# A change to a kernel

A Trainium2 kernel in raw Bass. Each change is traced through the code before it is run; then its result is given, and at the end why.

## The inputs

From the reference program:

~~~python
D_MODEL = 2048
BATCH = 1
SEQ = 256
DEPTH = 1
PLE_DIM = 256
MIX_WIDTH = D_MODEL
LRU_WIDTH = MIX_WIDTH // 2
LRU_BLOCKS = 16
LRU_BLOCK_DIM = LRU_WIDTH // LRU_BLOCKS
CONV_WIDTH = 4
LRU_C = 8.0
HEAD_DIM = 64
N_HEADS = (MIX_WIDTH - LRU_WIDTH) // HEAD_DIM
N_KV = 4
HEADS_PER_KV = N_HEADS // N_KV
KV_W = N_KV * HEAD_DIM
CMP_LEN = 32
CMP_STRIDE = 16
CMP_HIDDEN = 256
SEL_BLOCK = 64
N_SELECT = 16
N_LOCAL_FORCED = 2
WINDOW = 512
Q_BLOCK = 128
SEL_Q_CHUNK = 32
N_BUCKETS = 32
MAX_DISTANCE = 128
D_FF = 4 * D_MODEL
NORM_EPS = 1e-6
NEG_INF = -1e30
FORCE_SCORE = 1e4
IN_SIZES = (LRU_WIDTH, LRU_WIDTH, N_HEADS * HEAD_DIM, KV_W, KV_W, KV_W, KV_W, KV_W, KV_W, 3 * N_HEADS)
IN_DIM = sum(IN_SIZES)
SPLIT_POINTS = tuple(int(v) for v in np.cumsum(IN_SIZES)[:-1])
DEPTH_2 = 2
N_EVEN = (DEPTH_2 + 1) // 2
N_ODD = DEPTH_2 // 2
SB_HEADS = 8
SB_HEAD_DIM = 128
SB_WIDTH = SB_HEADS * SB_HEAD_DIM
SB_BLOCK = 128
GLA_HEADS = 8
GLA_DK = 64
GLA_DV = 128
GLA_GATE_RANK = 16
def setup_inputs(seed=0):
    out = dict(first_inputs(seed))
    for name, value in second_inputs(seed + 1).items():
        if name != "x":
            out[name + "_2"] = value
    return out
def setup_inputs(seed=0):
    import zlib
    import numpy as np
    out = dict(_drawn_inputs(seed))
    spreads = {}
    factors = {'lru_ba': 8.0,
     'lru_bx': 8.0,
     'cmp_pe_k': 4.219,
     'b_gate_2': 2.683,
     'gla_norm_gain_2': 8.0,
     's5_lambda_re_2': 8.0,
     's5_b_re_2': 2.994,
     's5_b_im_2': 3.067,
     's5_c_re_2': 2.982,
     's5_c_im_2': 3.005}
    for name, (base, spread) in spreads.items():
        noise = np.random.default_rng([zlib.crc32(name.encode()), seed]).standard_normal(out[name].shape)
        drawn = base * np.exp(spread * noise) if base else spread * noise
        out[name] = __import__('jax').numpy.asarray(drawn.astype(out[name].dtype))
    for name, factor in factors.items():
        out[name] = (out[name] * factor).astype(out[name].dtype)
    return out
~~~

## The kernel

This version passes the check below. Parts that the changes do not touch are left out, as marked.

~~~python
import numpy as np
import math
from contextlib import ExitStack
import concourse.bass as bass
from concourse import mybir
F32 = mybir.dt.float32
FR = mybir.dt.float32r
ALU = mybir.AluOpType
ACT = mybir.ActivationFunctionType
AX = mybir.AxisListType
P = 128
T = 256
D = 2048
DT = D // P
HALF = 8
EPS = 1e-6
KB = 1024
LT = 8
NH, NG, HD = 16, 4, 64
NCMP = 15
# ... lines 21 to 42 left out
    at, table = 0, {}
# ... lines 44 to 52 left out
COL, NCOL = {}, 0
# ... lines 54 to 56 left out
def build(nc, plan, x_t, stream, columns, p_t, lru_w, onehot, rel_bias, toeplitz, sb_mask, gla_masks,
          gate_up, s5_b, s5_c, out):
    PH, NPAIRS = phases(plan)
    sems = {}
    ctx = ExitStack()
    def sem(name):
        if name not in sems:
            sems[name] = ctx.enter_context(nc.semaphore(name))
        return sems[name]
    BASE = 16640
    def at(name, kib, shape, dtype=F32):
        return nc.alloc_sbuf_tensor_at(name, shape, dtype, offset=BASE + int(kib * KB))
    res = at("res", 0, [P, DT, T])
    act = at("act", 16, [P, DT, 2 * T], FR)
    w_raw = at("w_raw", 48, [P, 4, HALF * P])
    w_hi = at("w_hi", 64, [P, 4, HALF * P], FR)
    w_lo = at("w_lo", 80, [P, 4, HALF * P], FR)
    low = at("low", 96, [P, 2, T])
    ev = at("ev", 98, [P, 2, T])
    fv = at("fv", 100, [P, 2, T])
    sg = at("sg", 102, [P, 2, T])
    rms = at("rms", 104, [P, T])
    ssum = at("ssum", 105, [P, T])
    rstd = at("rstd", 106, [P, T])
    cols = at("cols", 107, [P, NCOL])
    eps_col = at("eps_col", 110.5625, [P, 1])
    lru_c = at("lru_c", 110.59375, [P, LT])
# ... lines 84 to 88 left out
    neg_upper = at("neg_upper", 112.25, [P, P])
    A = 112.75
    z = at("z", A, [P, 49, T])
    lru_x = at("lru_x", A + 38, [P, LT, T])
# ... lines 93 to 99 stand in the diff
    rel = at("rel", A + 73.5, [33, NH])
    rel_rows = at("rel_rows", A + 76, [NH, 384])
    blk = at("blk", A + 78, [P, 2, 16, NG * NCMP])
    blk_s = at("blk_s", A + 46, [P, 2, 16, 2 * NG * NCMP], FR)
    hid = at("hid", A + 62, [P, 2, 2, NG * NCMP])
    k_cmp = at("k_cmp", A + 63, [P, NG * NCMP])
    v_cmp = at("v_cmp", A + 64, [NCMP, NG * HD])
# ... lines 107 to 113 left out
    stat = at("stat", A + 50, [P, 256])
# ... lines 115 to 117 left out
    sq = at("sq", A + 54, [P, DT, T])
    pj = at("pj", A, [P, DT, T])
    act_g = at("act_g", A + 54, [P, DT, 2 * T], FR)
# ... lines 121 to 165 left out
    def col(name, n=None):
        a, b = COL[name]
        return cols[:, a:b] if n is None else cols[:, a + n:a + n + 1]
    def gain2(layer, which):
        return lambda k: col("norms2", 64 * layer + 16 * which + k)
    bank = [ctx.enter_context(nc.psum_tensor(f"bank{w}", [P, 512], F32)) for w in range(2)]
# ... lines 172 to 190 left out
    acts = [n for n in ["in1", "out1", "mlp", "gate", "in2", "out2", "ffn0", "glu", "ffn1"]
            if n in ("mlp", "ffn0", "ffn1") and n in plan
            or n in ("in1", "out1") and "mix1" in plan or n == "gate" and "ple" in plan
            or n in ("in2", "out2") and "mix2" in plan or n == "glu" and "s5" in plan]
    ACTS = {n: k for k, n in enumerate(acts)}
    adds = [n for n in ["post1", "post_mlp", "gate", "post2", "post_ffn0", "post_s5", "post_ffn1"]
            if n in NORM or n == "gate" and "ple" in plan]
    ADDS = {n: DT * (k + 1) for k, n in enumerate(adds)}
    before = {"in1": 0, "mlp": ADDS.get("post1", 0), "gate": ADDS.get("post_mlp", 0),
              "in2": ADDS.get("gate", 0), "ffn0": ADDS.get("post2", 0), "s5": ADDS.get("post_ffn0", 0),
# ... lines 201 to 207 stand in the diff
    SQUARED, n_ = {}, 0
    for name_ in order:
        if not name_.startswith("post"):
            SQUARED[name_] = n_
            n_ += 8 if name_ in ("lru", "nsa") else DT
    YSQ = {name_: k * (2 * (DT - 1) + 1) for k, name_ in enumerate(POSTS)}
# ... lines 214 to 223 left out
    hi_ready, lo_ready = sem("hi_ready"), sem("lo_ready")
    halves_used, low_copied, drained = sem("halves_used"), sem("low_copied"), sem("drained")
    act_hi, act_ready = sem("act_hi"), sem("act_ready")
    squared, y_squares, sum_spread = sem("squared"), sem("y_squares"), sem("sum_spread")
    root_taken, rstd_ready, scaled = sem("root_taken"), sem("rstd_ready"), sem("scaled")
    res_added = sem("res_added")
# ... lines 230 to 241 stand in the diff
        return lambda k: (res_added, before[name] - DT + k + 1) if before[name] else x_piece(k)
    def split_pair(i, step, evacuate, last=False):
        step(i, 3)
# ... lines 245 to 251 left out
    def run_phase(eng, name, step, evacuate, unroll=False, behind=None, alone=False, skip=0, tail=None, quiet=0, lone=None):
        a, b = PH[name]
        first = a
        a += skip
        end = b == NPAIRS
        if behind:
            if quiet:
                if a == 0:
                    split_pair(0, step, evacuate)
                    a = 1
                with eng.Fori(a, first + quiet) as i:
                    split_pair(i, step, evacuate)
                a = first + quiet
            def with_more(i, w):
                if lone and i == b - 1:
                    if w == 0:
                        lone(i)
                        behind(2 * (i - first))
                    return
                (tail if tail and i == b - 1 else evacuate)(i, w)
                behind(2 * (i - first) + w)
            for i in range(a, b):
                split_pair(i, step, with_more, alone and i == b - 1)
            return
        if unroll:
            for i in range(a, b):
                split_pair(i, step, evacuate, i == NPAIRS - 1)
            return
        if a == 0:
            split_pair(0, step, evacuate)
            a = 1
        with eng.Fori(a, b - 1 if end or tail else b) as i:
            split_pair(i, step, evacuate)
        if end or tail:
            split_pair(b - 1, step, tail or evacuate, end)
    def window(t, tile, p0, l2):
        v = t[p0:p0 + 64, tile, :].rearrange("p (n l) -> p n l", l=16)
        lo_ = v[:, 0:NCMP, l2:16:2].rearrange("p n l -> p l n")
        hi_ = v[:, 1:NCMP + 1, l2:16:2].rearrange("p n l -> p l n")
# ... lines 291 to 293 left out
        return v[:, :, size // 2:size] if second else v[:, :, 0:size // 2]
    block = ctx.enter_context(nc.Block())
    @block.sync
# ... lines 297 to 304 stand in the diff
                sp_eng.wait_ge(lo_ready, 4 * i + (q - 3))
                load(i, q)
        sp_eng.wait_ge(lo_ready, 4 * g0)
        sp_eng.wait_ge(sem("k_mm"), 1)
        sp_eng.wait_ge(sem("c_done"), 8)
        for q in range(4):
            load(g0, q)
        with sp_eng.Fori(g0 + 1, NPAIRS) as i:
            for q in range(4):
                sp_eng.wait_ge(lo_ready, 4 * i + (q - 3))
                load(i, q)
        for k in range(0, DT, 4):
            sp_eng.wait_ge(res_added, ADDS[adds[-1]] - DT + k + 4)
            sp_eng.dma_start(out.rearrange("(k p) t -> p k t", p=P)[:, k:k + 4, :], res[:, k:k + 4, :]).then_inc(sem("stored"), 16)
        sp_eng.wait_ge(sem("stored"), 64)
# ... lines 320 to 333 stand in the diff
                s.wait_ge(halves_used, 4 * i + (q - 3))
            a(w_hi[:, q, :], w_raw[:, q, :], ACT.Copy).then_inc(hi_ready, 1)
        def copy_low(i, w, n=T, src=bank):
            s.wait_ge(halves_used, 4 * i + (2 * w + 2))
            a(low[:, w, 0:n], src[w][:, n:2 * n], ACT.Copy).then_inc(low_copied, 1)
# ... lines 339 to 341 left out
        def lone_low(i):
            s.wait_ge(halves_used, 4 * i + 4)
            a(low[:, 0, :], bank[0][:, T:2 * T], ACT.Copy).then_inc(low_copied, 2)
        def norm(name, src, kt, sq_t, width, ready):
            n = NORM[name]
            for k in range(kt if ready else 0):
                s.wait_ge(*ready(k))
                a(sq_t[:, k, :], src[:, k, :], ACT.Square).then_inc(squared, 1)
            s.wait_ge(sum_spread, n + 1)
            a(rms[:, :], m[5][:, 0:T], ACT.Sqrt, bias=eps_col[:, :], scale=1.0 / width).then_inc(root_taken, 1)
        def root(name):
            s.wait_ge(sum_spread, NORM[name] + 1)
            a(rms[:, :], m[5][:, 0:T], ACT.Sqrt, bias=eps_col[:, :], scale=1.0 / D).then_inc(root_taken, 1)
        def root_table():
            a(no_use[:, :], eps_col[:, :], ACT.Sqrt)
        def enter_stage(post, pre, gain):
# ... lines 358 to 360 left out
            for k in range(DT):
                s.wait_ge(res_added, before[pre] - DT + k + 1)
                a(act[:, k, 0:T], res[:, k, :], ACT.Copy, scale=gain(k)).then_inc(act_hi, 1)
                a(y[:, k, :], res[:, k, :], ACT.Square).then_inc(squared, 1)
            hi(first + 1, 0)
            hi(first + 1, 1)
            root(pre)
            hi(first + 1, 2)
        def act_high(name, src, ready):
            for k in range(DT):
                s.wait_ge(*ready(k))
# ... lines 372 to 399 stand in the diff
                    a(lru_r[:, j, :], m[j % 2][:, 0:T], ACT.Sigmoid, bias=col("lru_ba", j)).then_inc(sem("lru_sig"), 1)
                    a(lru_i[:, j, :], m[j % 2][:, T:2 * T], ACT.Sigmoid, bias=col("lru_bx", j)).then_inc(sem("lru_sig"), 1)
                if u == 28:
                    s.wait_ge(sem("lru_vec"), 1)
                    a(lru_a[:, :, :], lru_r[:, :, :], ACT.Exp).then_inc(sem("lru_act"), 1)
                if u == 29:
# ... lines 406 to 412 stand in the diff
                    s.wait_ge(sem("lru_vec"), 3)
# ... lines 414 to 421 stand in the diff
            for lo_c, hi_c, off in ((128, 384, 127), (0, 128, 255)):
                src = bass.AP(toeplitz.tensor, off, [[383, P], [384 * P, NH], [1, hi_c - lo_c]])
                s.dma_start(bias[:, :, lo_c:hi_c], src).then_inc(sem("bias_loaded"), 16)
            s.wait_ge(sem("lru_vec"), 13)
            for kv in range(2):
                s.wait_ge(sem("blk_pe"), kv + 1)
                a(blk_s[:, kv, :, 0:60], blk[:, kv, :, :], ACT.Copy).then_inc(sem("blk_hi"), 1)
            s.wait_ge(sem("tok_mm"), 1)
            for tb in range(2):
                a(v_tok[:, tb, :, :], m[2 + tb][:, :].rearrange("p (a f) -> p a f", a=2), ACT.Copy).then_inc(sem("tok_cp"), 1)
            s.wait_ge(sem("tok_mm"), 2)
            a(g_tok[:, :, :], m[4][:, 0:96].rearrange("p (b c) -> p b c", b=2), ACT.Copy).then_inc(sem("tok_cp"), 1)
            def cmp_low(i, w):
                copy_low(i, w, 60)
                s.wait_ge(drained, 2 * i + w + 1)
                a(hid[:, i - PH["cmp"][0], w, :], ev[:, w, 0:60], ACT.Gelu_apprx_tanh).then_inc(sem("hid_ready"), 1)
            run_phase(s, "cmp", hi, cmp_low, unroll=True)
            s.wait_ge(sem("cmp_mm"), 1)
            a(k_cmp[:, :], m[0][:, 0:60], ACT.Copy).then_inc(sem("cmp_cp"), 1)
            a(v_cmp[:, :], m[1][0:NCMP, 0:256], ACT.Copy).then_inc(sem("cmp_cp"), 1)
            for k in range(8):
                a(lru_n[:, k, :], z[:, k, :], ACT.Square).then_inc(squared, 1)
            s.wait_ge(sem("cmp_vec"), 3)
            a(p_cmp[:, :, :], p_cmp[:, :, :], ACT.Exp).then_inc(sem("cmp_exp"), 1)
# ... lines 446 to 455 left out
            def att_copy(hh):
                if hh % 2 == 0:
                    s.wait_ge(sem("pct_mm"), hh // 2 + 1)
                    a(pt_cmp[:, (hh // 2) % 2, :, :], m[5][0:NCMP, :].rearrange("n (h t) -> n h t", h=2),
                      ACT.Copy).then_inc(sem("pct_cp"), 1)
# ... lines 461 to 477 left out
            norm("nsa", z[:, 8:16, :], 8, z[:, 24:32, :], LT * P, lambda k: (sem("o_cp"), 8))
# ... lines 479 to 482 left out
        def up1_low(i, w, src=bank):
# ... lines 484 to 488 left out
        def up2_low(i, w, src=bank):
# ... lines 490 to 544 left out
        if "ple" in plan:
            i0, g0 = PH["proj"][0], PH["gate"][0]
# ... lines 547 to 680 left out
        if "s5" in plan:
            norm("s5", res, DT, u5_sq, D, stream_ready("s5"))
            g0 = PH["glu"][0]
# ... lines 684 to 703 left out
            def gelu(b, n):
# ... lines 705 to 707 left out
                for i in range(4):
                    for even in range(2):
                        q0 = 64 * (i % 2) + 32 * even
                        src = (five_a, five_c)[b][2 * n + i // 2][q0:q0 + 32, 0:(k1 - k0) * width].rearrange("p (k c) -> p k c", c=width)
                        if even:
                            first, end, src = 128 * b, 128 * b + 128, src[:, :, 0:64]
                        else:
                            first, end, src = (127, 256, src) if b else (1, 126, src[:, :, 1:64])
# ... lines 716 to 763 left out
    def _(v):
        e = nc.vector
        steps = [0]
        def chain(ins):
            steps[0] += 1
            ins.then_inc(sem("dve_chain"), 1)
            v.wait_ge(sem("dve_chain"), steps[0])
        def lo(i, q):
            v.wait_ge(hi_ready, 4 * i + (q + 1))
            e.tensor_tensor(w_lo[:, q, :], w_raw[:, q, :], w_hi[:, q, :].bitcast(F32), ALU.subtract).then_inc(lo_ready, 1)
        def drain(i, w, dst, n=T, src=bank):
            v.wait_ge(low_copied, 2 * i + (w + 1))
            e.tensor_tensor(dst, src[w][:, 0:n], low[:, w, 0:n], ALU.add).then_inc(drained, 1)
        def lone_drain(i, dst):
            v.wait_ge(low_copied, 2 * i + 2)
            e.tensor_tensor(dst, bank[0][:, 0:T], low[:, 0, :], ALU.add).then_inc(drained, 2)
            v.wait_ge(drained, 2 * i + 2)
        def square_last():
            e.tensor_tensor(sq[:, DT - 1, :], y[:, DT - 1, :], y[:, DT - 1, :], ALU.mult).then_inc(last_square, 1)
        def add_residual(post, gain, low_part=None, between=None):
            n, base = NORM[post], DT * POSTS.index(post)
            v.wait_ge(root_taken, n + 1)
            e.reciprocal(rstd[:, :], rms[:, :]).then_inc(rstd_ready, 1)
            v.wait_ge(rstd_ready, n + 1)
            def scale(k):
                e.scalar_tensor_tensor(y[:, k, :], y[:, k, :], gain(k), rstd[:, :], ALU.mult, ALU.mult).then_inc(y_scaled, 1)
            scale(0)
            for k in range(DT):
# ... lines 792 to 794 left out
                e.tensor_tensor(res[:, k, :], res[:, k, :], y[:, k, :], ALU.add).then_inc(res_added, 1)
# ... lines 796 to 802 left out
        def enter_stage(post, post_gain, pre, gain):
            first = PH[FIRST[pre]][0]
            lo(first, 3)
            def low_part(k):
                v.wait_ge(act_hi, DT * ACTS[pre] + k + 1)
                e.scalar_tensor_tensor(act[:, k, T:2 * T], res[:, k, :], gain(k), act[:, k, 0:T].bitcast(F32),
                                       ALU.mult, ALU.subtract).then_inc(act_ready, 1)
# ... lines 810 to 812 left out
            v.wait_ge(root_taken, NORM[pre] + 1)
            e.reciprocal(rms[:, :], rms[:, :]).then_inc(rstd_ready, 1)
            lo(first + 1, 2)
            v.wait_ge(rstd_ready, NORM[pre] + 1)
        def norm(name, src, kt, gain, dst):
            n = NORM[name]
            v.wait_ge(root_taken, n + 1)
            e.reciprocal(rstd[:, :], rms[:, :]).then_inc(rstd_ready, 1)
            v.wait_ge(rstd_ready, n + 1)
            for k in range(kt):
                e.scalar_tensor_tensor(dst[:, k, :], src[:, k, :], gain(k), rstd[:, :],
# ... lines 824 to 832 stand in the diff
            return evacuate
        def drain_last(i, dst, add=None):
            v.wait_ge(halves_used, 4 * i + 4)
            if add is None:
                e.tensor_copy(dst, bank[1][:, T:2 * T]).then_inc(low_copied, 1)
            else:
                e.tensor_tensor(dst, add, bank[1][:, T:2 * T], ALU.add).then_inc(low_copied, 1)
            v.wait_ge(low_copied, 2 * i + 2)
            e.tensor_tensor(dst, dst, bank[1][:, 0:T], ALU.add).then_inc(drained, 1)
            v.wait_ge(drained, 2 * i + 2)
        def store_tail(i, w):
            if w == 0:
                drain(i, w, y[:, DT - 2, :])
            else:
# ... lines 847 to 874 stand in the diff
                        v.wait_ge(sem("lru_conv"), 4 * j + s_)
                        c0 = COL["conv_w"][0] + 8 * (3 - s_) + j
                        e.scalar_tensor_tensor(lru_x[:, j, s_:T], z[:, j, 0:T - s_], cols[:, c0:c0 + 1], lru_x[:, j, s_:T],
                                               ALU.mult, ALU.add).then_inc(sem("lru_conv"), 1)
                if u == 27:
                    v.wait_ge(sem("lru_sig"), 16)
# ... lines 881 to 887 stand in the diff
                                e.tensor_copy(blk[64 * l2:64 * l2 + 64, 0, 8 * part:8 * part + 8, g * NCMP:(g + 1) * NCMP],
                                              src).then_inc(sem("blk_k"), 1)
                if u == 29:
                    v.wait_ge(sem("lru_act"), 1)
                    e.tensor_tensor(z[:, 0:LT, :], lru_a[:, :, :], lru_a[:, :, :], ALU.mult).then_inc(vec, 1)
                if u == 30:
                    v.wait_ge(sem("lru_act"), 2)
                    v.wait_ge(vec, 2)
                    e.scalar_tensor_tensor(z[:, 0:LT, :], z[:, 0:LT, :], 1.0, lru_r[:, :, :], ALU.add, ALU.mult).then_inc(vec, 1)
# ... lines 897 to 907 left out
                    for k in range(4 * (u - 34), 4 * (u - 34) + 4):
                        e.tensor_tensor_scan(lru_i[:, k, :], lru_a[:, k, :], lru_x[:, k, :], 0.0, ALU.mult, ALU.add).then_inc(vec, 1)
                if u == 36:
# ... lines 911 to 917 stand in the diff
                                ALU.subtract).then_inc(sem("blk_ready"), 1)
            run_phase(v, "cmp", lo, lambda i, w: drain(i, w, ev[:, w, 0:60], 60), unroll=True)
            v.wait_ge(sem("cmp_scores"), 1)
            pc = p_cmp[:, :, :]
            for h in range(2):
                chain(e.scalar_tensor_tensor(p_cmp[:, h:32:2, :], m[h][:, 0:240].rearrange("p (j n) -> p j n", n=NCMP), HD ** -0.5,
                                             bias_cmp[:, :, :, :].rearrange("p b h n -> p (b h) n")[:, h:32:2, :],
                                             ALU.mult, ALU.add))
            e.tensor_reduce(stat[:, 0:32], pc, AX.X, ALU.max).then_inc(sem("cmp_vec"), 1)
            v.wait_ge(sem("cmp_vec"), 1)
            e.tensor_tensor(pc, pc, stat[:, 0:32].unsqueeze(2).to_broadcast([P, 32, NCMP]), ALU.subtract).then_inc(sem("cmp_vec"), 2)
# ... lines 929 to 935 left out
            e.tensor_tensor(pc, pc, stat[:, 0:32].unsqueeze(2).to_broadcast([P, 32, NCMP]), ALU.mult).then_inc(sem("cmp_p"), 1)
            v.wait_ge(sem("bias_loaded"), 32)
            n_lru = NORM["lru"] + 1
            for it in range(NH + 1):
                b, o = it % 2, (it + 1) % 2
                if it < NH:
                    if it >= 2:
                        v.wait_ge(sem("pt_mm"), 2 * it - 2)
                    for at_ in range(2):
                        v.wait_ge(sem("s_mm"), 2 * it + at_ + 1)
                        e.scalar_tensor_tensor(s_att[:, b, at_, :], m[at_][:, 0:384], HD ** -0.5, bias[:, it, :], ALU.mult, ALU.add).then_inc(sem("s_bias"), 1)
                if it:
                    v.wait_ge(sem("att_exp"), it)
                    e.reciprocal(stat[:, 112 + 8 * o:116 + 8 * o], stat[:, 96 + 8 * o:100 + 8 * o]).then_inc(sem("att_inv"), 1)
                if it < NH:
                    v.wait_ge(sem("s_bias"), 2 * it + 2)
                    e.tensor_reduce(stat[:, 80 + 8 * b:82 + 8 * b], s_att[:, b, :, 0:128], AX.X, ALU.max).then_inc(sem("att_top"), 1)
                    e.tensor_reduce(stat[:, 82 + 8 * b:84 + 8 * b], s_att[:, b, :, 128:384], AX.X, ALU.max).then_inc(sem("att_top"), 1)
# ... lines 954 to 976 left out
        def up1(i, w, src=bank):
# ... lines 978 to 981 left out
        def up2(i, w, src=bank):
# ... lines 983 to 1106 left out
        if "ple" in plan:
            i0, g0 = PH["proj"][0], PH["gate"][0]
# ... lines 1109 to 1119 left out
            def gate(i, w, src=bank):
# ... lines 1121 to 1143 left out
        if "mix2" in plan:
# ... lines 1145 to 1229 left out
            for it in range(24):
                n = 2 if it % 3 == 2 else 4
                s0 = 4 * (it % 3)
# ... lines 1233 to 1252 left out
        if "s5" in plan:
# ... lines 1254 to 1284 left out
            def scan(h, c, step):
# ... lines 1286 to 1291 left out
                if step == 0:
                    ins = e.tensor_tensor(prod[:, h, :, :, :], lam[:, h, :, :, :],
                                          prev[:, :, g].unsqueeze(1).to_broadcast([P, 2, 2, 32]), ALU.mult)
                elif step == 1:
                    ins = e.tensor_tensor(now, now, prod[:, h, 0, :, :], ALU.add)
                else:
                    ins = e.tensor_tensor(now, now, prod[:, h, 1, ::-1, :], ALU.add)
# ... lines 1299 to 1327 left out
            def glu_tail(i, w):
                if w == 0:
                    glu(i, w)
                else:
                    drain_last(i, ev[:, 1, :])
                    v.wait_ge(gate_ready, GATES["glu"] + DT)
                    e.tensor_tensor(y[:, DT - 1, :], sg[:, 0, :], ev[:, 1, :], ALU.mult).then_inc(sem("glu_y"), 1)
# ... lines 1335 to 1341 left out
    def _(g):
# ... lines 1343 to 1352 left out
        def act_low(name, src, tiles_=range(DT)):
            for k in tiles_:
                g.wait_ge(act_hi, DT * ACTS[name] + k + 1)
                e.tensor_tensor(act[:, k, T:2 * T], src(k), act[:, k, 0:T].bitcast(F32), ALU.subtract).then_inc(act_ready, 1)
        def s5_zero():
            g.wait_ge(act_ready, DT * (ACTS["ffn0"] + 1))
            e.memset(bl_dia[:, :, :, :], 0.0).then_inc(sem("b_zero"), 1)
        def square_sum(name, begin, ready):
            g.wait_ge(sum_spread, NORM[name])
            e.memset(ssum[:, :], 0.0).then_inc(y_squares, 1)
            for k in range(DT - 1):
                i, w = k // 2, k % 2
                begin(i, w)
                g.wait_ge(*ready(i, w))
# ... lines 1367 to 1376 stand in the diff
            square_sum("post1", lambda i, w: None, lambda i, w: (drained, 2 * i + (2 * PH["out1"][0] + w + 1)))
        def feed_forward(layer, name, paired):
            for (s_, gr, n, up, down, f0, y0) in GROUPS:
                if s_ != layer:
                    continue
                def f_low(tile, w):
                    g.wait_ge(f_hi, f0 + 1 + tile)
                    e.tensor_tensor(ffn[:, tile, T:2 * T], fv[:, w, :], ffn[:, tile, 0:T].bitcast(F32), ALU.subtract).then_inc(f_ready, 1)
# ... lines 1385 to 1393 left out
                def accumulate(i, w):
                    g.wait_ge(drained, 2 * i + (2 * PH[down][0] + w + 1))
                    e.tensor_tensor(y[:, 2 * i + w, :], y[:, 2 * i + w, :], ev[:, w, :], ALU.add).then_inc(y_acc, 1)
                if name == "ffn0" and gr == 2:
                    g.wait_ge(halves_used, 4 * PH[down][0])
# ... lines 1399 to 1407 left out
        if "ple" in plan:
# ... lines 1409 to 1411 left out
            for k in range(DT - 1):
                g.wait_ge(squared, SQUARED["in2"] + k + 1)
                g.wait_ge(sem("in2_sum"), k + 1)
                e.tensor_tensor(ssum[:, :], ssum[:, :], y[:, k, :], ALU.add).then_inc(sem("in2_sum"), 1)
        if "mix2" in plan:
            e.memset(one_row[:, :], 1.0).then_inc(sem("one_row"), 1)
            g.wait_ge(sem("gla_cum"), 4)
            for l in range(LEVELS):
# ... lines 1420 to 1426 left out
                e.tensor_tensor(dv[:, :, half:size], cv[:, :, half:size], mid, ALU.subtract).then_inc(sem("lv_sub"), 1)
            g.wait_ge(sem("gn_si"), 1)
            def gate(k):
# ... lines 1430 to 1445 left out
            square_sum("post2", lambda i, w: None, lambda i, w: (drained, 2 * i + (2 * PH["out2"][0] + w + 1)))
        if "ffn0" in plan:
            feed_forward("ffn0", "ffn0", True)
        if "s5" in plan:
            g.wait_ge(res_added, before["s5"])
# ... lines 1451 to 1454 left out
            act_low("glu", lambda k: y5[:, k, :])
            square_sum("post_s5", lambda i, w: None, lambda i, w: (sem("glu_y"), 2 * i + (w + 1)))
        if "ffn1" in plan:
            feed_forward("ffn1", "ffn1", True)
    @block.tensor
    def _(pe):
# ... lines 1461 to 1467 stand in the diff
            for h in range(2):
                q = 2 * w + h
                pe.wait_ge(lo_ready, 4 * i + (q + 1))
                for k in range(hk):
                    wt = slice(k * P, (k + 1) * P)
                    if tile_ready:
                        pe.wait_ge(*tile_ready(h * hk + k))
                    mm(bank[w][:, 0:2 * n], w_hi[:, q, wt], x(h * hk + k, 0, 2 * n), start=(h == 0 and k == 0), stop=False)
                for k in range(hk):
                    wt = slice(k * P, (k + 1) * P)
                    last = mm(bank[w][:, n:2 * n], w_lo[:, q, wt], x(h * hk + k, 0, n), start=False,
                              stop=(h == 1 and k == hk - 1))
                last.then_inc(halves_used, 3 if lone and h else 1)
        def first_pair(pre, act=act, squares=True):
            i = PH[FIRST[pre]][0]
            def add_square(k):
                pe.wait_ge(squared, SQUARED[pre] + k + 1)
                last = mm(m[5][:, 0:T], ones[:, :], y[:, k, :], start=(k == 0), stop=(k == DT - 1))
# ... lines 1486 to 1492 stand in the diff
                    pe.wait_ge(act_ready, DT * ACTS[pre] + k + 1)
                    for w in range(2):
                        mm(m[w][:, :], w_hi[:, 2 * w + h, wt], act[:, k, :], start=(k == 0), stop=False)
                    for w in range(2):
                        last = mm(m[w][:, T:2 * T], w_lo[:, 2 * w + h, wt], act[:, k, 0:T], start=False, stop=(k == DT - 1))
                    if k8 == HALF - 1:
                        last.then_inc(halves_used, 1 + 2 * h)
                    if k and squares:
                        add_square(k - 1)
            if squares:
                add_square(DT - 1)
# ... lines 1504 to 1530 stand in the diff
                for w in range(2):
                    if lone and i == end - 1:
                        if w == 0:
                            unit(i, w, x, kt, lone=True)
                            behind(2 * (i - start))
                    else:
                        unit(i, w, x, kt)
                        behind(2 * (i - start) + w)
        x_act = lambda k, a_, b_: act[:, k, a_:b_]
# ... lines 1540 to 1557 left out
        def norm(name, squares=None, kt=DT):
            if squares is None:
                pe.wait_ge(y_squares, YSQ[name] + 2 * (DT - 1) + 1)
                mm(m[5][:, 0:T], ones[:, :], ssum[:, :], start=True, stop=False)
                pe.wait_ge(last_square, POSTS.index(name) + 1)
                mm(m[5][:, 0:T], ones[:, :], sq[:, DT - 1, :], start=False, stop=True).then_inc(sum_spread, 1)
                return
            for k in range(kt):
                pe.wait_ge(squared, SQUARED[name] + k + 1)
                last = mm(m[5][:, 0:T], ones[:, :], squares[:, k, :], start=(k == 0), stop=(k == kt - 1))
            last.then_inc(sum_spread, 1)
# ... lines 1569 to 1588 stand in the diff
                    pe.wait_ge(sem("lru_sig"), 2 * (j - 1))
                for wx in range(2):
                    for h in range(2):
# ... lines 1592 to 1599 stand in the diff
                        last = nc.tensor.transpose(m[2 + tb][:, 256 * at_ + 128 * f:256 * at_ + 128 * f + 128],
                                                   z[:, tile + f, 128 * tb:128 * tb + 128], ident[:, :])
            last.then_inc(sem("tok_mm"), 1)
# ... lines 1603 to 1711 left out
            gemm("gate", lambda k, a_, b_: act_g[:, k, a_:b_], 16, act_tile("gate"), entered="gate")
# ... lines 1713 to 1917 left out
        at = table[name][0] * 4
# ... lines 1919 to 1940 left out
        put("gate", tiles(w["gate"]))
# ... lines 1942 to 1970 left out
def kernel(plan=PLAN, **inputs):
# ... lines 1972 to 1985 left out
    cols = np.zeros((P, NCOL), np.float32)
# ... lines 1987 to 1997 left out
    put("lru_lambda", by_tile(a["lru_lambda"][0]))
# ... lines 1999 to 2011 left out
    lru = np.stack([a["lru_wa"][0], a["lru_wx"][0]]).reshape(2, LT, 2, HD, HD).transpose(2, 3, 0, 1, 4).reshape(P, 2, LT, HD)
# ... lines 2013 to 2030 left out
    build(nc, plan, out=out, **args)
    r = run(nc, [arrays], core_ids=[0])
    return np.ascontiguousarray(r.results[0]["out"].T)[None]
~~~

## The check

Each version is built for the chip and then run in the instruction-level simulator with its race detector on. The run must end, and the outputs must be finite and agree with the reference within bounds. A version can fail by a data race, a semaphore race, a deadlock, NaN or inf, wrong values, a read of memory that it has not written, or a refusal by the build. The simulator fills memory that was never written with NaN and refuses most reads of bytes that still belong to an earlier tile.

## Change 1, to the kernel above

~~~diff
--- before.py
+++ after.py
@@ -93,7 +93,8 @@
     lru_r = at("lru_r", A + 46, [P, LT, T])
     lru_i = at("lru_i", A + 54, [P, LT, T])
     lru_a = at("lru_a", A + 62, [P, LT, T])
-    lru_wt = at("lru_wt", A + 70, [P, 2, LT, HD])
+    lru_wt = at("lru_wt", A + 86, [P, 2, LT, HD])
+    lam8 = at("lam8", A + 90, [P, 64])
     bias_cmp = at("bias_cmp", A + 74, [P, 2, NH, NCMP])
     fwd_hot = at("fwd_hot", A + 70, [33, 511])
     rev_hot = at("rev_hot", A + 72, [33, 384])
@@ -201,7 +202,7 @@
               "ffn1": ADDS.get("post_s5", 0)}
     SCALED, n_ = {}, 0
     for name_ in order:
-        if name_ in ("in1", "lru", "nsa", "s5"):
+        if name_ in ("lru", "nsa", "s5"):
             SCALED[name_] = n_
             n_ += 8 if name_ in ("lru", "nsa") else DT
     POSTS = [n for n in order if n.startswith("post")]
@@ -230,12 +231,12 @@
     f_val, f_hi, f_ready, y_acc = sem("f_val"), sem("f_hi"), sem("f_ready"), sem("y_acc")
     gate_ready = sem("gate_ready")
     y_scaled, last_square = sem("y_scaled"), sem("last_square")
-    FIRST = {"gate": "gate", "mlp": "up1_0", "ffn0": "up2_0_0", "ffn1": "up2_1_0"}
+    FIRST = {"in1": "in1", "gate": "gate", "mlp": "up1_0", "ffn0": "up2_0_0", "ffn1": "up2_1_0"}
     LAST_GROUP = {"mlp": FF1_GROUPS - 1, "ffn0": len(FF2_GROUPS) - 1, "ffn1": len(FF2_GROUPS) - 1}
     scan_step = [sem(f"scan_step{h}") for h in range(2)]
     consts, setup = sem("consts"), sem("setup")
     PRIME = 2
-    NCONST = 16 * (5 if "mix1" in plan else 2)
+    NEARLY = 32 if "mix1" in plan else 0
     def x_piece(k):
         return sem(f"x_loaded{k // 4}"), 16
     def stream_ready(name):
@@ -297,8 +298,11 @@
     def _(sp_eng):
         def load(i, q):
             sp_eng.dma_start(w_raw[:, q, :], stream[4 * i + q, :, :]).then_inc(half_loaded[q], 16)
-        for q in range(4):
+        for q in (0, 2, 1, 3):
             load(0, q)
+        sp_eng.dma_start(cols[:, 16:NCOL], columns[:, 16:NCOL]).then_inc(consts, 16)
+        sp_eng.dma_start(neg_upper[:, :], sb_mask[:, 384:512]).then_inc(consts, 16)
+        sp_eng.dma_start(lru_wt[:, :, :, :], lru_w).then_inc(sem("lru_loaded"), 16)
         g0 = PH["glu"][0]
         with sp_eng.Fori(1, g0) as i:
             for q in range(4):
@@ -320,14 +324,14 @@
     @block.scalar
     def _(s):
         a = nc.scalar.activation
+        if "mix1" in plan:
+            s.dma_start(fwd_hot[:, :], onehot[:, 0:511]).then_inc(sem("hots"), 16)
+            s.dma_start(rel[0:32, :], rel_bias).then_inc(sem("hots"), 16)
+        s.dma_start(cols[:, 0:16], columns[:, 0:16]).then_inc(sem("first_gain"), 16)
         for k in range(0, DT, 4):
             s.dma_start(res[:, k:k + 4, :], x_t.rearrange("(k p) t -> p k t", p=P)[:, k:k + 4, :]).then_inc(x_piece(k)[0], 16)
-        s.dma_start(cols[:, :], columns).then_inc(consts, 16)
-        s.dma_start(neg_upper[:, :], sb_mask[:, 384:512]).then_inc(consts, 16)
         if "mix1" in plan:
-            s.dma_start(fwd_hot[:, :], onehot[:, 0:511]).then_inc(consts, 16)
-            s.dma_start(rev_hot[:, :], onehot[:, 511:895]).then_inc(consts, 16)
-            s.dma_start(rel[0:32, :], rel_bias).then_inc(consts, 16)
+            s.dma_start(rev_hot[:, :], onehot[:, 511:895]).then_inc(sem("rev_hot"), 16)
         def hi(i, q):
             s.wait_ge(half_loaded[q], 16 * (i + 1))
             if not (isinstance(i, int) and i == 0):
@@ -372,28 +376,43 @@
                 a(act[:, k, 0:T], src[:, k, :], ACT.Copy).then_inc(act_hi, 1)
         def scaled_ready(name, first=0):
             return lambda k: (scaled, SCALED[name] + k + 1)
-        for q in range(3):
-            hi(0, q)
         s.wait_ge(setup, 5)
-        s.wait_ge(consts, NCONST)
+        root_table()
+        hi(0, 0)
+        hi(0, 2)
         if "mix1" in plan:
+            s.wait_ge(sem("first_gain"), 16)
+            for k in range(DT):
+                if k == 4:
+                    hi(0, 1)
+                if k == 6:
+                    hi(0, 3)
+                s.wait_ge(*x_piece(k))
+                a(act[:, k, 0:T], res[:, k, :], ACT.Copy, scale=col("norm_mix_pre", k)).then_inc(act_hi, 1)
+                a(y[:, k, :], res[:, k, :], ACT.Square).then_inc(squared, 1)
+            hi(1, 0)
+            hi(1, 1)
+            root("in1")
+            hi(1, 2)
+            for w in range(2):
+                copy_low(0, w, src=m)
             s.wait_ge(sem("setup_mm"), 1)
-            a(rel_rows[:, :], m[0][0:NH, 0:384], ACT.Copy).then_inc(sem("setup_cp"), 1)
-            a(bias_cmp[:, :, :, :].rearrange("p b h n -> p b n h"),
-              m[1][:, 0:480].rearrange("p (b n h) -> p b n h", b=2, n=NCMP), ACT.Copy).then_inc(sem("setup_cp"), 1)
-            s.wait_ge(sem("setup_cp"), 2)
+            a(rel_rows[:, :], m[2][0:NH, 0:384], ACT.Copy).then_inc(sem("setup_cp"), 1)
+            for b in range(2):
+                j0 = 8 * NH * (1 - b)
+                a(bias_cmp[:, b, :, :].rearrange("p h n -> p n h"),
+                  m[3][:, j0:j0 + NCMP * NH].rearrange("p (n h) -> p n h", n=NCMP), ACT.Copy).then_inc(sem("setup_cp"), 1)
+            s.wait_ge(sem("setup_cp"), 1)
             s.dma_start(toeplitz, rel_rows[:, :].unsqueeze(1).to_broadcast([NH, P, 384])).then_inc(sem("toep_out"), 16)
-            s.dma_start(lru_wt[:, :, :, :], lru_w).then_inc(sem("lru_loaded"), 16)
-            s.wait_ge(sem("lam_neg"), 1)
-            a(stat[:, 24:32], stat[:, 8:16], ACT.Exp).then_inc(sem("lam_exp"), 1)
-            norm("in1", res, DT, sq, D, stream_ready("in1"))
-            act_high("in1", sq, scaled_ready("in1"))
             def value_blocks(g):
                 for l2 in range(2):
                     for part, src in enumerate(window(z, 26 + g // 2, 64 * (g % 2), l2)):
                         a(blk[64 * l2:64 * l2 + 64, 1, 8 * part:8 * part + 8, g * NCMP:(g + 1) * NCMP],
                           src, ACT.Copy).then_inc(sem("blk_v"), 1)
             def lru_behind(u):
+                if u == 17:
+                    s.wait_ge(sem("lam_neg"), 1)
+                    a(lam8[:, 24:32], lam8[:, 8:16], ACT.Exp).then_inc(sem("lam_exp"), 1)
                 j = u - 19
                 if 0 <= j < LT:
                     s.wait_ge(sem("lru_mm"), j + 1)
@@ -406,7 +425,7 @@
                     s.wait_ge(sem("lru_act"), 1)
                     a(lru_r[:, :, :], lru_r[:, :, :], ACT.Tanh, scale=-1.0).then_inc(sem("lru_act"), 1)
                 if u in (30, 31):
-                    s.wait_ge(drained, 28)
+                    s.wait_ge(sem("in1_z"), 28)
                     value_blocks(2 * (u - 30))
                     value_blocks(2 * (u - 30) + 1)
                 if u == 32:
@@ -414,8 +433,8 @@
                     a(lru_r[:, :, :], z[:, 0:LT, :], ACT.Sqrt).then_inc(sem("lru_act"), 1)
                 if u == 33:
                     a(z[:, LT:2 * LT, :], z[:, LT:2 * LT, :], ACT.Gelu_apprx_tanh).then_inc(sem("lru_act"), 1)
-            run_phase(s, "in1", hi, copy_low, behind=lru_behind, quiet=LT, lone=lone_low)
-            s.wait_ge(drained, 37)
+            run_phase(s, "in1", hi, copy_low, behind=lru_behind, skip=1, quiet=LT, lone=lone_low)
+            s.wait_ge(sem("in1_z"), 37)
             a(z[0:48, 36, :], z[0:48, 36, :], ACT.Sigmoid).then_inc(sem("gate_sig"), 1)
             s.wait_ge(halves_used, 4 * PH["in1"][1])
             s.wait_ge(sem("toep_out"), 16)
@@ -824,9 +843,12 @@
                                        ALU.mult, ALU.mult).then_inc(scaled, 1)
         e.memset(rel[32:33, :], NEG).then_inc(setup, 1)
         v.wait_ge(setup, 5)
-        v.wait_ge(consts, NCONST)
-        for q in range(3):
-            lo(0, q)
+        def first_lo(n):
+            q = (0, 2, 1, 3)[n]
+            v.wait_ge(hi_ready, n + 1)
+            e.tensor_tensor(w_lo[:, q, :], w_raw[:, q, :], w_hi[:, q, :].bitcast(F32), ALU.subtract).then_inc(lo_ready, 1)
+        for n in range(2):
+            first_lo(n)
         def store(name, dst, first=0):
             def evacuate(i, w):
                 drain(i, w, dst[:, 2 * (i - PH[name][0]) + w, :])
@@ -847,28 +869,59 @@
                 drain_last(i, y[:, DT - 1, :])
                 square_last()
         if "mix1" in plan:
-            c8 = lambda n: stat[:, 8 * n:8 * n + 8]
-            chain(e.tensor_scalar(c8(0), col("lru_lambda"), -1.0, None, ALU.mult))
-            chain(e.tensor_tensor(c8(1), c8(0), col("lru_lambda"), ALU.min))
-            e.tensor_scalar(c8(2), c8(0), 0.0, None, ALU.max).then_inc(sem("lam_neg"), 1)
-            v.wait_ge(sem("lam_exp"), 1)
-            chain(e.tensor_scalar(c8(4), c8(3), 2.0, None, ALU.add))
-            chain(e.reciprocal(c8(5), c8(4)))
-            chain(e.tensor_tensor(c8(4), c8(3), c8(5), ALU.mult))
-            chain(e.tensor_tensor(c8(5), c8(4), c8(4), ALU.mult))
-            chain(e.tensor_scalar(c8(6), c8(5), 1.0 / 17, 1.0 / 15, ALU.mult, ALU.add))
-            for k in (13, 11, 9, 7, 5, 3, 1):
-                chain(e.tensor_tensor(c8(6), c8(6), c8(5), ALU.mult))
-                chain(e.tensor_scalar(c8(6), c8(6), 1.0 / k, None, ALU.add))
-            chain(e.tensor_tensor(c8(6), c8(6), c8(4), ALU.mult))
-            chain(e.scalar_tensor_tensor(c8(6), c8(6), 2.0, c8(2), ALU.mult, ALU.add))
-            chain(e.tensor_scalar(lru_c[:, :], c8(6), -8.0, None, ALU.mult))
-            norm("in1", res, DT, lambda k: col("norm_mix_pre", k), sq)
+            v.wait_ge(sem("first_gain"), 16)
+            for k in range(DT):
+                if k in (5, 7):
+                    first_lo((k - 1) // 2)
+                v.wait_ge(act_hi, k + 1)
+                e.scalar_tensor_tensor(act[:, k, T:2 * T], res[:, k, :], col("norm_mix_pre", k), act[:, k, 0:T].bitcast(F32),
+                                       ALU.mult, ALU.subtract).then_inc(act_ready, 1)
+            lo(1, 0)
+            lo(1, 1)
+            v.wait_ge(root_taken, 1)
+            e.reciprocal(rms[:, :], rms[:, :]).then_inc(rstd_ready, 1)
+            lo(1, 2)
+            v.wait_ge(rstd_ready, 1)
+            def scaled_in1(i, w, src=bank):
+                drain(i, w, ev[:, w, :], src=src)
+                v.wait_ge(drained, 2 * i + (w + 1))
+                e.tensor_tensor(z[:, 2 * i + w, :], ev[:, w, :], rms[:, :], ALU.mult).then_inc(sem("in1_z"), 1)
+            def lone_in1(i):
+                lone_drain(i, ev[:, 0, :])
+                e.tensor_tensor(z[:, 36, :], ev[:, 0, :], rms[:, :], ALU.mult).then_inc(sem("in1_z"), 1)
+            for w in range(2):
+                scaled_in1(0, w, m)
+            c8 = lambda n: lam8[:, 8 * n:8 * n + 8]
+            def decay(part):
+                if part == 0:
+                    v.wait_ge(consts, NEARLY)
+                    chain(e.tensor_scalar(c8(0), col("lru_lambda"), -1.0, None, ALU.mult))
+                    chain(e.tensor_tensor(c8(1), c8(0), col("lru_lambda"), ALU.min))
+                    e.tensor_scalar(c8(2), c8(0), 0.0, None, ALU.max).then_inc(sem("lam_neg"), 1)
+                if part == 1:
+                    v.wait_ge(sem("lam_exp"), 1)
+                    chain(e.tensor_scalar(c8(4), c8(3), 2.0, None, ALU.add))
+                    chain(e.reciprocal(c8(5), c8(4)))
+                    chain(e.tensor_tensor(c8(4), c8(3), c8(5), ALU.mult))
+                    chain(e.tensor_tensor(c8(5), c8(4), c8(4), ALU.mult))
+                    chain(e.tensor_scalar(c8(6), c8(5), 1.0 / 17, 1.0 / 15, ALU.mult, ALU.add))
+                if part in (2, 3):
+                    for k in ((13, 11, 9, 7), (5, 3, 1))[part - 2]:
+                        chain(e.tensor_tensor(c8(6), c8(6), c8(5), ALU.mult))
+                        chain(e.tensor_scalar(c8(6), c8(6), 1.0 / k, None, ALU.add))
+                if part == 3:
+                    chain(e.tensor_tensor(c8(6), c8(6), c8(4), ALU.mult))
+                    chain(e.scalar_tensor_tensor(c8(6), c8(6), 2.0, c8(2), ALU.mult, ALU.add))
+                    chain(e.tensor_scalar(lru_c[:, :], c8(6), -8.0, None, ALU.mult))
             vec = sem("lru_vec")
             def lru_behind(u):
+                if u == 16:
+                    decay(0)
+                if 24 <= u < 27:
+                    decay(u - 23)
                 j = u - 16
                 if 0 <= j < LT:
-                    v.wait_ge(drained, j + 1)
+                    v.wait_ge(sem("in1_z"), j + 1)
                     e.tensor_scalar(lru_x[:, j, :], z[:, j, :], cols[:, COL["conv_w"][0] + 24 + j:COL["conv_w"][0] + 25 + j],
                                     col("conv_b", j), ALU.mult, ALU.add).then_inc(sem("lru_conv"), 1)
                     for s_ in (1, 2, 3):
@@ -881,7 +934,7 @@
                     e.tensor_tensor(lru_r[:, :, :], lru_r[:, :, :], lru_c[:, :].unsqueeze(2).to_broadcast([P, LT, T]),
                                     ALU.mult).then_inc(vec, 1)
                 if u == 28:
-                    v.wait_ge(drained, 26)
+                    v.wait_ge(sem("in1_z"), 26)
                     for g in range(NG):
                         for l2 in range(2):
                             for part, src in enumerate(window(z, 24 + g // 2, 64 * (g % 2), l2)):
@@ -911,7 +964,7 @@
                     v.wait_ge(sem("lru_act"), 4)
                     v.wait_ge(vec, 12)
                     e.tensor_tensor(z[:, 0:LT, :], lru_i[:, :, :], z[:, LT:2 * LT, :], ALU.mult).then_inc(vec, 1)
-            run_phase(v, "in1", lo, store("in1", z), behind=lru_behind, quiet=LT, lone=lambda i: lone_drain(i, z[:, 36, :]))
+            run_phase(v, "in1", lo, scaled_in1, behind=lru_behind, skip=1, quiet=LT, lone=lone_in1)
             for kv in range(2):
                 v.wait_ge(sem("blk_hi"), kv + 1)
                 e.tensor_tensor(blk_s[:, kv, :, 60:120], blk[:, kv, :, :], blk_s[:, kv, :, 0:60].bitcast(F32),
@@ -1367,10 +1420,7 @@
                 e.tensor_tensor(sq[:, k, :], y[:, k, :], y[:, k, :], ALU.mult).then_inc(y_squares, 1)
                 g.wait_ge(y_squares, YSQ[name] + 2 * k + 2)
                 e.tensor_tensor(ssum[:, :], ssum[:, :], sq[:, k, :], ALU.add).then_inc(y_squares, 1)
-        for k in range(0, DT, 4):
-            g.wait_ge(*x_piece(k))
         if "mix1" in plan:
-            act_low("in1", lambda k: sq[:, k, :])
             g.wait_ge(sem("lru_sig"), 16)
             e.tensor_tensor(lru_x[:, :, :], lru_x[:, :, :], lru_i[:, :, :], ALU.mult).then_inc(sem("lru_ix"), 1)
             act_low("out1", lambda k: lru_n[:, k, :] if k < 8 else z[:, 16 + k, :])
@@ -1461,7 +1511,8 @@
         mm = nc.tensor.matmul
         def unit(i, w, x, kt, n=T, tile_ready=None, two_back=False, lone=False):
             if two_back:
-                pe.wait_ge(drained, 2 * (i - 1) + (w - 1))
+                if i > 1:
+                    pe.wait_ge(drained, 2 * (i - 1) + (w - 1))
             elif not (isinstance(i, int) and i == 0):
                 pe.wait_ge(drained, 2 * i + (w - 1))
             hk = kt // 2
@@ -1486,7 +1537,7 @@
                 if k == DT - 1:
                     last.then_inc(sum_spread, 1)
             for h in range(2):
-                pe.wait_ge(lo_ready, 4 * i + 3 + h)
+                pe.wait_ge(lo_ready, 4 * i + (2 + 2 * h if pre == "in1" else 3 + h))
                 for k8 in range(HALF):
                     k = HALF * h + k8
                     wt = slice(k8 * P, k8 * P + P)
@@ -1504,27 +1555,23 @@
         def gemm(name, x, kt, tile_ready, behind=None, entered=None, after_first=None, quiet=None, lone=False):
             start, end = PH[name]
             if entered:
-                if entered == "gate":
-                    first_pair(entered, act_g, False)
-                else:
-                    first_pair(entered)
+                first_pair(entered, act_g if entered == "gate" else act, entered != "gate")
                 for w in range(2):
                     unit(start + 1, w, x, kt, two_back=True)
-                with pe.Fori(start + 2, end) as i:
-                    for w in range(2):
-                        unit(i, w, x, kt)
-                return
-            unit(start, 0, x, kt, tile_ready=tile_ready)
-            if after_first:
-                after_first()
-            if behind and not quiet:
-                behind(0)
-            unit(start, 1, x, kt)
-            if behind and not quiet:
-                behind(1)
-            looped = end if not behind else start + (quiet or 1)
-            if looped > start + 1:
-                with pe.Fori(start + 1, looped) as i:
+                begin = start + 2
+            else:
+                unit(start, 0, x, kt, tile_ready=tile_ready)
+                if after_first:
+                    after_first()
+                if behind and not quiet:
+                    behind(0)
+                unit(start, 1, x, kt)
+                if behind and not quiet:
+                    behind(1)
+                begin = start + 1
+            looped = end if not behind else start + quiet if quiet else begin
+            if looped > begin:
+                with pe.Fori(begin, looped) as i:
                     for w in range(2):
                         unit(i, w, x, kt)
             for i in range(looped, end):
@@ -1569,20 +1616,19 @@
         def act_tile(name):
             return lambda k: (act_ready, DT * ACTS[name] + k + 1)
         pe.wait_ge(setup, 5)
-        pe.wait_ge(consts, NCONST)
         if "mix1" in plan:
-            mm(m[0][0:NH, 0:384], rel[:, :], rev_hot[:, :], start=True, stop=True)
-            for b in range(2):
-                for n in range(NCMP):
-                    s0 = 224 + 128 * b - 16 * n
-                    last = mm(m[1][:, (b * NCMP + n) * NH:(b * NCMP + n + 1) * NH], fwd_hot[:, s0:s0 + 128], rel[:, :], start=True, stop=True)
-            last.then_inc(sem("setup_mm"), 1)
-            norm("in1", sq)
+            pe.wait_ge(sem("hots"), 32)
+            for n in range(NCMP + 8):
+                s0 = 352 - 16 * n
+                mm(m[3][:, n * NH:(n + 1) * NH], fwd_hot[:, s0:s0 + 128], rel[:, :], start=True, stop=True)
+            pe.wait_ge(sem("rev_hot"), 16)
+            mm(m[2][0:NH, 0:384], rel[:, :], rev_hot[:, :], start=True, stop=True).then_inc(sem("setup_mm"), 1)
             def lru_gates(u):
                 j = u - 18
                 if not 0 <= j < LT:
                     return
                 if j == 0:
+                    pe.wait_ge(consts, NEARLY)
                     pe.wait_ge(sem("lru_loaded"), 16)
                 pe.wait_ge(sem("lru_conv"), 4 * j + 4)
                 if j >= 2:
@@ -1592,8 +1638,8 @@
                         pr = slice(64 * h, 64 * h + 64)
                         last = mm(m[j % 2][pr, wx * T:(wx + 1) * T], lru_wt[pr, wx, j, :], lru_x[pr, j, :], start=True, stop=True)
                 last.then_inc(sem("lru_mm"), 1)
-            gemm("in1", x_act, 16, act_tile("in1"), behind=lru_gates, quiet=LT, lone=True)
-            pe.wait_ge(drained, 2 * PH["in1"][1])
+            gemm("in1", x_act, 16, act_tile("in1"), behind=lru_gates, entered="in1", quiet=LT, lone=True)
+            pe.wait_ge(sem("in1_z"), 37)
             for tb in range(2):
                 for at_, tile in enumerate((30, 34)):
                     for f in range(2):
~~~

### Trace

1. The hunks, in order.
- SBUF: `lru_wt` moves from A+70 to A+86, and `lam8` is new at A+90.
- "in1" leaves `SCALED` and enters `FIRST`; `NCONST` becomes `NEARLY` = 32.
- Sync: pair 0 loads in order (0, 2, 1, 3); `cols[:, 16:NCOL]`, `neg_upper` and `lru_wt` are loaded here.
- Scalar: constants use `hots`, `first_gain` and `rev_hot`. Pair 0 is split in order 0, 2, 1, 3, interleaved with unnormalised `act` and squares in `y`. Low copies of pair 0 read `m`; setup results come from m[2] and m[3]; `lam8` is read at u=17; waits move to `in1_z`.
- Vector: `first_lo`, low parts of `act`, `scaled_in1`, `decay` in pieces, `skip=1`.
- Gpsimd: the x waits and `act_low("in1")` go.
- Tensor: `two_back` is guarded, `first_pair` serves in1 with a new `lo_ready` threshold, `gemm` is restructured, setup products go to m[2] and m[3].

2. Space. `lru_wt` holds 2·8·64·4 = 4096 bytes, so A+86 to A+90; `lam8` holds 256 bytes. Their end is 16640 + (112.75+90.25)·1024 = 224512, below 229376. `act_g` ends exactly at A+86. `fwd_hot` (A+70 to A+72) no longer lies under `lru_wt`, so the early weight load does not hit it. Some neighbours are left out, so overlap with those stays undecided.

3. Constants. Both `consts` DMAs must land before 32 is reached, and the first vector use of `lru_lambda` is in `decay(0)` after `v.wait_ge(consts, NEARLY)`. Scalar reads `lam8[:, 8:16]` after `lam_neg`, which a later instruction increments behind chained waits. Tensor waits for `hots` 32 before `fwd_hot` and `rel`, and `rel[32:33]` is covered by `setup` 5. That `norm_mix_pre` sits in columns 0 to 15 depends on lines left out.

4. Setup products. The old slice start was 224+128b-16n; the new one is 352-16n. For b=1 the match is n directly; for b=0 it is n+8. The copy uses `j0 = 8 * NH * (1 - b)`, giving 128 columns for b=0, which is 8 slices. The largest index is 14+8 = 22, and the loop makes 23 slices, 368 columns, inside one bank. These agree.

5. Pair 0 high parts. Scalar issues `hi(0, 0)`, `hi(0, 2)`, then `hi(0, 1)` at k=4 and `hi(0, 3)` at k=6. `hi_ready` reaches 1, 2, 3, 4 for q = 0, 2, 1, 3. `first_lo(n)` waits for n+1 and maps n through (0, 2, 1, 3), so each subtract follows its own high part. `lo_ready` therefore counts 1 after q0, 2 after q2, 3 after q1, 4 after q3.

6. Tensor on pair 0. For h=0 it needs slots 0 and 2 and waits for 4·0+2 = 2: both are done. For h=1 it needs 1 and 3 and waits for 4. `halves_used` goes to 1 after h=0 and 4 after h=1. `hi(1, 0)` waits for 1, when slot 0 is free; `hi(1, 1)` waits for 2, met only at 4. No early overwrite of `w_hi` follows.

7. Pair 0's vector steps also progress: `first_lo(2)` at k=5 comes after scalar's k=4 point, and `first_lo(3)` at k=7 after its k=6 point. The `act_hi` waits before these need only k+1 tiles, so no cycle forms here.

8. Is `w_raw` refilled safely given the permuted count? The sync loop starts at `with sp_eng.Fori(1, g0) as i` and its unchanged wait is `sp_eng.wait_ge(lo_ready, 4 * i + (q - 3))`. For i=1 the thresholds are:
- q=0 waits for 1, when slot 0 has been split: safe.
- q=1 waits for 2. By step 5 that value means slots 0 and 2 are done. Slot 1 is not.
- q=2 waits for 3, after slot 2: safe.
- q=3 waits for 4: safe.
So `load(1, 1)` writes `w_raw[:, 1, :]` once q0 and q2 are split.

9. Does another wait hold `load(1, 1)` back? Its queue predecessors are the four loads, three constant DMAs, and `load(1, 0)`, none followed by a completion wait. The reader `hi(0, 1)` needs `half_loaded[1]` at 16 and comes only after scalar has handled tiles 0 to 3 of `res`; `first_lo(2)` reads the same bytes still later. No semaphore leads from either reader to `load(1, 1)`. Even the earlier `load(0, 1)` need not have landed: `lo_ready` 2 proves slots 0 and 2 only. The Trainium skill's page on DMA says two DMAs on one queue are not ordered in completion, so their writes to slot 1 are unordered as well. The suspicion follows through to a failure.

10. A second consequence: both DMAs add to `half_loaded[1]`, so the wait for 16 in `hi(0, 1)` could be met by mixed increments. That is possible if both are in flight, while the unordered overwrite stands on every schedule. For i=2, q=1 the threshold is 6, and pair 1 uses the normal order, so slot 1 is done; the defect is confined to the first refill.

11. Remaining places. Output scaling: `drain` into `ev`, a wait on `drained` 2i+w+1, then multiply by `rms`; consumers were moved to `in1_z`, with 36+1 = 37 increments. `two_back` at i=1 skips its wait, but pair 1 uses `bank` while pair 0 used `m`. For i=2, w=0 the unit waits for `drained` 3, which covers pair 1's bank 0. These close.

12. Forecast: the slot 1 refill against `hi(0, 1)` and `first_lo(2)` is the earliest fault, present whatever the timing. A semaphore race on `half_loaded[1]` is the rival report, and wrong values would come only after either. A data race is expected.

Verdict before the run: it fails with a data race (chance of passing: 5 in 100).

### Result

The version failed with a data race.

~~~text
RaceCondition: Single-core race (core 0)
WRITE(w_raw_51) without proper synchronization with prior op READ(w_raw_51) which is Activation instruction #20, but this WRITE is only synchronized with Activation instructions through #11. The current op is SDMA packets on HWDGE queue of SP (qSPDynamicHW) engines 0,1,2,3,4,5,6,7,8,9,10,11,12,13,14,15 (#8 on engine 0).
Prior Instruction I-306 : ACT Activation wait:S[half_loaded1]>=16 out=[dt.float32r@w_hi_52_set+1024:[[4096, 128], [1, 1024]]] in=[dt.float32@w_raw_51_set+1024:[[4096, 128], [1, 1024]], 0, 1, 0] func=ActivationFunctionType.Copy  update:S[hi_ready]++1
Current Instruction I-194 :  SP DMACopy out=[dt.float32@w_raw_51_set+1024:[[4096, 128], [1, 1024]], R64[SP_bcreg0_lo:SP_bcreg0_hi]] in=[dt.float32@stream_set:R[SP_tmp_192][[1024, 128], [1, 1024]], R64[SP_bcreg0_lo:SP_bcreg0_hi]] queue=qSPDynamicHW mode=Copy oob_is_err=True cce_op=AluOpType.bypass single_packet=False ant_dge_precooked=True  update:S[half_loaded1]+=16
~~~

## Trying a fix

Step 8 found it: Current Instruction I-194 is `load(1, 1)`, writing `w_raw[:, 1, :]`; Prior Instruction I-306, Activation #20, is `hi(0, 1)`. The WRITE is synchronized only through #11. Pair 1 must refill slots in split order 0, 2, 1, 3, waiting for `lo_ready` 1 to 4.

~~~diff
--- before.py
+++ after.py
@@ -305,5 +305,8 @@
         sp_eng.dma_start(lru_wt[:, :, :, :], lru_w).then_inc(sem("lru_loaded"), 16)
         g0 = PH["glu"][0]
-        with sp_eng.Fori(1, g0) as i:
+        for n, q in enumerate((0, 2, 1, 3)):
+            sp_eng.wait_ge(lo_ready, n + 1)
+            load(1, q)
+        with sp_eng.Fori(2, g0) as i:
             for q in range(4):
                 sp_eng.wait_ge(lo_ready, 4 * i + (q - 3))
~~~

Each refill of pair 1 now follows the `hi` and `first_lo` that read its slot, so both the bytes and `half_loaded[q]` are ordered. Pair 2 begins at `lo_ready` 5 as before, and no cycle forms, since pair 0 needs no refill. The waits on `halves_used` stay sound because it steps from 1 to 4. The main risk is a hidden second fault where `y`, `lru_wt` or `lam8` meets a left-out tensor. Chance of passing: 83 in 100.

The patched version failed with a data race.

~~~text
RaceCondition: Single-core race (core 0)
WRITE(low_54) without proper synchronization with prior op READ(low_54) which is DVE instruction #26, but this WRITE is only synchronized with DVE instructions through #23.
Prior Instruction I-3933 : DVE TensorTensor wait:S[low_copied]>=1 out=[dt.float32@ev_55_set:[[512, 128], [1, 256]]] in=[dt.float32@m0_set:[[512, 128], [1, 256]], dt.float32@low_54_set:[[512, 128], [1, 256]]] op=AluOpType.add  update:S[drained]++1
Current Instruction I-402 : ACT Activation wait:S[halves_used]>=R[Activation_tmp_399] out=[dt.float32@low_54_set:[[512, 128], [1, 256]]] in=[dt.float32@bank0_set+256:[[512, 128], [1, 256]], 0, 1, 0] func=ActivationFunctionType.Copy  update:S[low_copied]++1
~~~

### A second try, on top of the first

The first fault is gone; a second one that it hid now shows. Prior Instruction I-3933, DVE instruction #26, is the `drain` in `scaled_in1(0, 0, m)`, reading `low[:, 0, :]`. Current Instruction I-402 is Activation's loop form of `copy_low`, reading `bank0` and writing the same `low` half. Its wait at i=1 is `halves_used` 6. Formerly `unit(1, 0)` waited for `drained` 1, so `halves_used` carried the drain's completion. With `entered="in1"`, `two_back=True` and the guard `if i > 1`, pair 1 waits for no drain, so Activation is synchronized only through DVE #23. `bank` differs from `m`, but `low` is shared. Activation must see `drained` 2 before pair 1's copies, covering both halves. A wait there keeps Tensor's two-back start; from pair 2 on, `unit` waits for 3 and 4.

~~~diff
--- before.py
+++ after.py
@@ -437,4 +437,5 @@
                 if u == 33:
                     a(z[:, LT:2 * LT, :], z[:, LT:2 * LT, :], ACT.Gelu_apprx_tanh).then_inc(sem("lru_act"), 1)
+            s.wait_ge(drained, 2)
             run_phase(s, "in1", hi, copy_low, behind=lru_behind, skip=1, quiet=LT, lone=lone_low)
             s.wait_ge(sem("in1_z"), 37)
~~~

Both pair 0 drains finish before Activation rewrites either half of `low`. No cycle forms: those drains need `low_copied` 2, `root_taken` 1 and `hi(1, 2)`, all issued earlier by Activation. The third `drained` increment needs `low_copied` 3, which comes after the wait, so the count stays exact. `ev` is used only by Vector in this phase, ordered by its waits on `drained`. The remaining risk is a further hidden fault in the moved buffers or in left-out lines. Chance of passing: 77 in 100.

The patched version passed the check.

The run confirms that both patches together pass the check; the patched version was not run on a chip. The last patch cures the fault on `low`: both pair 0 drains finish before `copy_low` of pair 1. For `low[:, 0, :]` a wait for `drained` 1 would do. It gives up the overlap of `hi(1, 3)` with the drains of pair 0, and that of the first low copy with the second drain; with the first drain that copy may not overlap.

## Why change 1 failed

The deciding rule comes from the code: a count such as `lo_ready` proves the splits in the order of their increments, not in the order of the slot numbers. In the passing kernel pair 0 was split in order, so `lo_ready` 2 meant slots 0 and 1.

The second fault has its own rule: a rewrite of a staging buffer must be ordered after its last reader on another engine, by a wait of its own or through another engine's, even when the PSUM banks differ. `low` had none of its own and borrowed the `drained` wait of `unit`.

A chip would be exposed too: `lo_ready` 2 does not hold the DMA back until slot 1 has been read, and the Trainium skill's DMA page gives ordering only through completion semaphores. Pair 0 could use pair 1's weights.

The trace in hindsight. The forecast was right. Steps 8 and 9 decided it. Step 11 is false in "These close": it weighs the banks and leaves out `low`, which pairs 0 and 1 share, and the run of the first try reports that race. Step 10's mixed increments on `half_loaded[1]` were not reported; in the patched version slot 1's refill follows `lo_ready` 3. Steps 2 and 3 left overlap and the column layout to left-out lines.

To carry over. When a change permutes the order in which buffer slots are consumed, recompute every wait on the count that tracks them, the refiller's included, against that order. When a unit skips its `drained` wait, also check staging buffers such as `low`, beyond the PSUM banks.
